# A change to a kernel

A Trainium2 kernel in raw Bass. Each change is traced through the code before it is run; then its result is given, and at the end why.

## The inputs

From the reference program:

~~~python
D_MODEL = 1024
BATCH = 1
SEQ = 256
DEPTH = 1
MEM_LEN = 256
D_MIX = D_MODEL
SSD_DIM = D_MIX // 2
SSD_HEAD_DIM = 64
SSD_HEADS = SSD_DIM // SSD_HEAD_DIM
SSD_GROUPS = 2
SSD_STATE = 64
CONV_K = 4
CHUNK = 128
SB_DIM = D_MIX - SSD_DIM
SB_HEAD_DIM = 64
SB_HEADS = SB_DIM // SB_HEAD_DIM
Q_BLOCK = 128
XA_HEADS = 4
XA_HEAD_DIM = 128
XA_DIM = XA_HEADS * XA_HEAD_DIM
D_FF = 4 * D_MODEL
EPS = 1e-5
GN = SSD_GROUPS * SSD_STATE
CONV_DIM = SSD_DIM + 2 * GN
IN_DIM = SSD_DIM + CONV_DIM + SSD_HEADS + 3 * SB_DIM
DEPTH_2 = 2
N_MIXERS = 2
N_CONV_LAYERS = (DEPTH_2 + N_MIXERS - 1) // N_MIXERS
N_NSA_LAYERS = DEPTH_2 // N_MIXERS
CONV_WIDTH = 31
N_HEADS = 16
HEAD_DIM = 64
N_KV = 4
GROUP = N_HEADS // N_KV
ROT_DIM = HEAD_DIM // 4
ROPE_THETA = 500000.0
CMP_LEN = 32
CMP_STRIDE = 16
CMP_HIDDEN = 256
SEL_LEN = 64
SEL_TOPK = 16
WINDOW = 512
D_FF_2 = 2816
FFN_CONV_WIDTH = 3
EPS_2 = 1e-6
PROJ_SIZES = (N_HEADS * HEAD_DIM,) + (N_KV * HEAD_DIM,) * 6 + (3 * N_HEADS,)
def setup_inputs(seed=0):
    out = dict(first_inputs(seed))
    for name, value in second_inputs(seed + 1).items():
        if name != "x":
            out[name + "_2"] = value
    return out
def setup_inputs(seed=0):
    import zlib
    import numpy as np
    out = dict(_drawn_inputs(seed))
    spreads = {}
    factors = {'conv_b': 3.416,
     'ssd_norm_g': 4.237,
     'sb_norm_g': 4.076,
     'norm_xa_g': 8.0,
     'norm_mem_g': 8.0,
     'norm_ff_g': 3.09,
     'conv_b_pw1_2': 3.88,
     'conv_ln_b_2': 4.075,
     'nsa_q_norm_2': 8.0,
     'nsa_kc_norm_2': 8.0,
     'nsa_ks_norm_2': 8.0,
     'nsa_kw_norm_2': 8.0,
     'nsa_pe_k_2': 8.0,
     'ffn_b_dw_2': 4.377}
    for name, (base, spread) in spreads.items():
        noise = np.random.default_rng([zlib.crc32(name.encode()), seed]).standard_normal(out[name].shape)
        drawn = base * np.exp(spread * noise) if base else spread * noise
        out[name] = __import__('jax').numpy.asarray(drawn.astype(out[name].dtype))
    for name, factor in factors.items():
        out[name] = (out[name] * factor).astype(out[name].dtype)
    return out
~~~

## The kernel

This version passes the check below. Parts that the changes do not touch are left out, as marked.

~~~python
from contextlib import ExitStack
import numpy as np
import concourse.bass as bass
from concourse import mybir
P = 128
T = 256
TT = T // P
D = 1024
KD = D // P
CH = 1024
RAW = 6
SPL = 4
AHEAD = 3
# ... lines 14 to 17 left out
CONV_W = 31
QUADS = 6
OWN = CONV_W - 4 * QUADS
EARLY = 3
STACKED = T + 4 * (QUADS - 1)
UPS = 4
# ... lines 24 to 31 left out
LAYERS = [("xbc", 6), ("q", 4), ("k", 4), ("z", 4), ("v", 4), ("mem_k", 4), ("mem_v", 4), ("w_out", 8),
          ("xq", 4), ("xo", 4), ("ff", 2 * FF_TILES), ("pw1", 16), ("pw2", 8), ("ffn0", 3 * UP_TILES),
          ("nsa_kc", 2), ("nsa_vc", 2), ("nsa_ks", 2), ("nsa_kw", 2), ("nsa_q", 2),
          ("ck_w1", 4), ("cv_w1", 4), ("nsa_q2", 6), ("nsa_v", 4), ("nsa_out", 8), ("ffn1", 3 * UP_TILES)]
START = {}
_n = 0
for _name, _count in LAYERS:
    START[_name] = _n
# ... lines 40 to 43 left out
VECTORS = [("mix_g", 8), ("conv_w", 24), ("conv_b", 6), ("d_skip", 4), ("ssd_g", 4), ("sb_g", 4), ("xa_g", 8),
           ("mem_g", 8), ("ff_g", 8), ("final_g", 8), ("mix2_g", 16), ("ffn2_g", 16), ("b_pw1", 16),
           ("w_dw", 8 * 4 * QUADS), ("w_own", 8 * OWN), ("b_dw", 8), ("ln_g", 8), ("ln_b", 8), ("b_pw2", 8),
# ... lines 47 to 70 left out
NORMS = ["mix", "mem", "ssd", "sb", "xa", "ff", "mix2_0", "final", "ln", "ffn2_0", "mix2_1", "ffn2_1"]
# ... lines 72 to 79 left out
PREPS = ["mix", "xa", "ff", "mix2_0", "ffn2_0", "mix2_1", "ffn2_1"]
PREP = {n: i for i, n in enumerate(PREPS)}
GAIN = {"mix": "mix_g", "xa": "xa_g", "ff": "ff_g", "mix2_0": "mix2_g", "mix2_1": "mix2_g",
        "ffn2_0": "ffn2_g", "ffn2_1": "ffn2_g"}
GY_BASE = {"mem": 0, "mixer": 8, "pw2": 16}
Y_BASE = {"mem": 0, "mixer": 8, "xa": 16, "pw2": 20, "nsa": 28}
SUMMED = ["mem", "xa", "ffn2_0", "ffn2_1"]
def program(nc, x_d, mem_d, stream_d, vec_d, const_d, small_d, out_d):
    stack = ExitStack()
    with stack:
# ... lines 90 to 92 left out
        def sem(name):
            if name not in sems:
                sems[name] = stack.enter_context(nc.semaphore(name))
            return sems[name]
        X = sb("X", [P, KD, T])
        G = sb("G", [P, KD, T])
        GY = sb("GY", [P, KD, T])
        SQ = sb("SQ", [P, KD, T])
        sb("shift", [P, 432])
        XH, XL = sb("XH", [P, KD, T], F32R), sb("XL", [P, KD, T], F32R)
        YH, YL = sb("YH", [P, KD, T], F32R), sb("YL", [P, KD, T], F32R)
        sb("shift_back", [P, 80])
        WR = sb("WR", [P, RAW, CH])
        WH, WL = sb("WH", [P, SPL, CH], F32R), sb("WL", [P, SPL, CH], F32R)
        VEC = sb("VEC", [P, N_VEC])
        CON = sb("CON", [P, N_CONST])
        SML = sb("SML", [P, N_SMALL])
        sb("keep_places", [P, 136])
        LNV = sb("LNV", [P, T])
        RS = sb("RS", [P, T])
        RS2 = sb("RS2", [P, T])
        SSUM = sb("SSUM", [P, T])
        ONES = sb("ONES", [P, P])
        EPS = sb("EPS", [P, 2])
        RST = sb("RST", [P, TT])
        def group(specs):
            inner = ExitStack()
            got = {n: sb(n, s, dt, inner) for n, s, dt in specs}
            inner.close()
            return got
        A = group([("XP", [P, 6, T + 4], F32), ("CV", [P, 6, T], F32), ("XB", [P, 6, T], F32),
                   ("ZT", [P, 4, T], F32), ("QT", [P, 4, T], F32), ("KT", [P, 4, T], F32),
                   ("V", [P, TT, 512], F32), ("MEM", [P, KD, T], F32),
                   ("MK", [P, 4, T], F32), ("MV", [P, TT, 512], F32),
                   ("DTR", [P, TT, 8], F32), ("DT", [P, TT, 8], F32), ("DTE", [P, TT, 8], F32), ("AN", [P, TT, 8], F32),
                   ("EAL", [P, 8], F32), ("ABC", [P, TT, 8, P], F32), ("MM0", [P, 8, P], F32),
                   ("BT", [P, P], F32),
                   ("CBM", [P, 4, P], F32), ("ACL", [P, 3, 8], F32), ("DS", [P, 8], F32), ("DSX", [P, 12], F32)])
        XP, CV, XB, ZT, QT, KT, V, MEM = (A[n] for n in ("XP", "CV", "XB", "ZT", "QT", "KT", "V", "MEM"))
        MK, MV, DTR, DT, DTE, AN, EAL = (A[n] for n in ("MK", "MV", "DTR", "DT", "DTE", "AN", "EAL"))
        ABC, BT = (A[n] for n in ("ABC", "BT"))
        CE = SQ[:, 4:6, :].rearrange("p k (h l) -> p (k h) l", h=2)
        MM = (A["MM0"], ABC[:, 1])
        SEG = (CV[:, 0:4, :].rearrange("p k (h l) -> p (k h) l", h=2),
               XP.rearrange("p k t -> p (k t)")[:, 0:1024].rearrange("p (h l) -> p h l", h=8))
        EA = ABC[:, 0]
        XC = MEM[:, 4:8, :].rearrange("p k t -> p (k t)").rearrange("p (a n) -> p a n", a=2)
        XCD = CV[:, 4:6, :].rearrange("p k t -> p (k t)")
        CBM, ACL, DS, DSX = (A[n] for n in ("CBM", "ACL", "DS", "DSX"))
        ST = SQ[:, 7]
        SBE = MEM[:, 0:4, :].rearrange("p k t -> p (k t)").rearrange("p (a n) -> p a n", a=2)
        SBP = G[:, 2:8, :].rearrange("p k t -> p (k t)").rearrange("p (a n) -> p a n", a=4)
# ... lines 145 to 151 stand in the diff
        PICK_BOTH, PICK_FIRST = CX[:, 2, 0:P], CX[:, 2, P:2 * P]
        G12, EPS12 = CX[:, 3, 0:KD], CX[:, 3, KD:KD + 1]
        C = group([("GU", [P, 2, T], F32), ("UH", [P, 2, T], F32R), ("UL", [P, 2, T], F32R),
                   ("TA", [P, 2, T], F32), ("AP_", [P, 2, T + 2], F32), ("CA", [P, 2, T], F32),
                   ("SA", [P, 2, T], F32), ("VA", [P, 2, T], F32)])
        GU, UH, UL, TA, APD, CA, SA, VA = (C[n] for n in ("GU", "UH", "UL", "TA", "AP_", "CA", "SA", "VA"))
        E = group([("HS", [P, 6, 2, T], F32),
                   ("QN", [P, 8, T], F32), ("QP", [P, 8, T], F32), ("KN", [P, 2, T], F32), ("KR", [P, 4, T], F32),
                   ("KCV", [P, 4, T], F32), ("CBUF", [P, 2, 4, T], F32),
                   ("NV", [P, TT, 512], F32), ("GT", [P, TT, 48], F32), ("RSN", [P, TT], F32),
                   ("ZF", [P, 2, 16, 60], F32),
                   ("H1T", [P, 2, T], F32), ("H1", [P, 2, 60], F32), ("KB", [P, 2, P], F32),
                   ("KC", [P, 60], F32), ("KS", [P, 2, 60], F32), ("VB", [P, 2, P], F32), ("GQ8", [P, 2], F32),
                   ("CM", [P, 4, 32], F32),
                   ("RM", [P, 3, 2, 4], F32), ("RM3", [P, 3, 2, 3], F32), ("RG", [P, 3, 2, 3], F32),
                   ("IDR", [P, P], F32R), ("NCR", [P, 2, P], F32R)])
        acc = stack.enter_context(nc.psum_tensor("acc", [P, 2, 512], F32))
        big = stack.enter_context(nc.psum_tensor("big", [P, 4, 512], F32))
        mis = stack.enter_context(nc.psum_tensor("mis", [P, 2, 512], F32))
        raw_loaded = [sem(f"raw_loaded{i}") for i in range(RAW)]
        w_high, w_low, w_used = sem("w_high"), sem("w_low"), sem("w_used")
        acc_free = sem("acc_free")
        x_ready, xh_ready, xl_ready = sem("x_ready"), sem("xh_ready"), sem("xl_ready")
        gy_ready, yh_ready, yl_ready = sem("gy_ready"), sem("yh_ready"), sem("yl_ready")
        sq_ready, nps_ready, rstd_ready = sem("sq_ready"), sem("nps_ready"), sem("rstd_ready")
        dve_chain, act_chain, pool_chain = sem("dve_chain"), sem("act_chain"), sem("pool_chain")
        def vec(name, i=0):
            return VEC[:, VCOL[name] + i:VCOL[name] + i + 1]
        def gain(name, k):
            if name == "mix2_0":
                return G12[:, k:k + 1]
            return vec(GAIN[name], 8 * int(name[-1]) + k if name[-2] == "_" else k)
        def x_count(name, k):
            return 8 * (PREP[name] - 1) + k + 1
        def con(name, a=0, b=None):
            w = dict(CONSTS)[name]
            return CON[:, CCOL[name] + a:CCOL[name] + (w if b is None else b)]
        def small(name):
            return SML[:, SCOL[name]:SCOL[name] + dict(SMALLS)[name]]
        last_chunk = N_CHUNKS
        TILE = {}
        n = 0
        for name, count in [("xbc", 6), ("q", 4), ("k", 4), ("z", 4), ("v", 2), ("mem_k", 4), ("mem_v", 2),
                            ("w_out", 8), ("xq", 4), ("ff", FF_TILES), ("pw1", 16), ("pw2", 8),
                            ("ffn0", 2 * UP_TILES), ("nsa_kc", 2), ("nsa_vc", 2), ("nsa_ks", 2), ("nsa_kw", 2),
                            ("nsa_q", 2), ("ck_w1", 1), ("cv_w1", 1), ("nsa_q2", 6), ("nsa_v", 2), ("nsa_out", 8), ("ffn1", 2 * UP_TILES)]:
# ... lines 198 to 203 left out
        class Chain:
            def __init__(self, eng, sem_):
                self.eng, self.sem, self.base, self.k, self.turn, self.per = eng, sem_, 0, 0, None, 0
            def add(self, ins):
# ... lines 208 to 213 left out
            def link(self, ins):
                self.eng.wait_ge(self.sem, self.add(ins))
# ... lines 216 to 227 left out
            def to(self, n):
                while self.issued < min(n, last_chunk):
                    self.one(0, 0, self.issued)
                    self.issued += 1
# ... lines 232 to 264 left out
        ZH, ZL = (y.rearrange("p k t -> p (k t)")[:, 0:1920].rearrange("p (s b n) -> p s b n", s=2, b=16)
                  for y in (YH, YL))
# ... lines 267 to 446 left out
        def act_nsa(act, ch, sp, rstd):
# ... lines 448 to 479 left out
            for n in range(NORMED + 1):
# ... lines 481 to 492 left out
                if n == 3:
# ... lines 494 to 496 left out
                    for tt in range(TT):
                        last = ch.add(act.activation(GT[:, tt], big[:, 3, 64 * tt:64 * tt + 48], ACT.Exp,
# ... lines 499 to 511 left out
            for i in range(STEPS + 5):
                if i < STEPS:
# ... lines 514 to 516 left out
                    for e in range(2):
                        for tt, (a, b) in ((1, (0, T)), (0, (T, P + T))):
# ... lines 519 to 521 left out
                            if (e, tt) != (1, 0):
                                ch.add(ins)
# ... lines 524 to 533 left out
                if i >= 6 and i % 2 == 0:
                    j = (i - 6) // 2
                    act.wait_ge(sem("at_o"), 2 * j + 2)
                    act.activation(YH[:, j], acc[:, j % 2, 0:T], ACT.Copy).then_inc(yh_ready, 1)
        def dve_nsa(dve, ch, sp, used, scaled, rstd_done):
            link = ch.link
            link(dve.tensor_scalar(GQ8[:, 0:1], vec("q_g"), 0.125, None, ALU.mult))
# ... lines 541 to 548 left out
            def normed(n):
                dve.wait_ge(sem("hrs_done"), n + 1)
                x = KN[:, n % 2] if n < 4 else QN[:, n - 4]
                g = vec("ks_g") if n < 2 else vec("kw_g") if n < 4 else GQ8[:, 0:1]
                dve.scalar_tensor_tensor(x, QR[:, n % 2], g, RH[:, n % 2], ALU.mult, ALU.mult).then_inc(sem("hqn_done"), 1)
            def rotated(n):
# ... lines 555 to 561 left out
                if n < 4:
                    dve.wait_ge(sem("hrot_read"), n + 1)
                    dve.tensor_tensor(KR[:, n], T1[:, n % 2], T2[:, n % 2], ALU.add).then_inc(sem("kr_done"), 1)
            def positions(kv):
                dve.wait_ge(sem(f"cbuf_loaded{kv}"), 64)
                pe_ = "pe_k" if kv == 0 else "pe_v"
                for a in range(2):
                    x = CBUF[:, kv, :, 16 * a:16 * a + 240].rearrange("p g (n b two) -> p b g n two", b=8, two=2)[:, :, :, :, 0]
                    v = VEC[:, VCOL[pe_] + 8 * a:VCOL[pe_] + 8 * a + 8].unsqueeze(2).unsqueeze(2).broadcast_to([P, 8, 4, N_CMP])
                    last = ch.add(dve.tensor_tensor(ZF[:, kv, 8 * a:8 * a + 8, :].rearrange("p b (g n) -> p b g n", g=4),
                                                    x, v, ALU.add))
# ... lines 573 to 586 left out
            def hidden_turned():
# ... lines 588 to 590 left out
                ch.add(dve.tensor_copy(H1[:, :, :], h1[:, 0, :, 0:60]))
                for s_ in range(2):
                    for ht in range(2):
# ... lines 594 to 596 left out
                        last = ch.add(dve.tensor_copy(o, x))
# ... lines 598 to 605 left out
            def compressed_keys():
                dve.wait_ge(sem("kc_rs"), 1)
                dve.wait_ge(sem("kc_copied"), 1)
                for s_ in range(2):
                    for e in range(2):
                        h, g = slice(64 * e, 64 * e + 64), 2 * s_ + e
                        dve.scalar_tensor_tensor(KB[h, s_, 16 * e:16 * e + N_CMP], KC[h, 15 * g:15 * g + 15], vec("kc_g")[h],
# ... lines 613 to 654 left out
            dve.tensor_tensor(by_tile, big[:, 0:2, 0:T].rearrange("p t (h n) -> p t h n", h=16)[:, :, :, 0:N_CMP],
                              mask("cmp_neg"), ALU.add).then_inc(sem("sc_read"), 1)
# ... lines 657 to 664 left out
            def compressed_softmax():
                dve.wait_ge(sem("sc_exp"), 1)
                link(dve.tensor_tensor(by_tile, by_tile, mask("cmp_01"), ALU.mult))
                link(dve.tensor_reduce(CM[:, 1, :], s_all, AX, ALU.add))
# ... lines 669 to 676 left out
            for i in range(STEPS + 5):
# ... lines 678 to 694 left out
                if i >= 6 and i % 2 == 0:
                    j = (i - 6) // 2
                    dve.wait_ge(yh_ready, Y_BASE["nsa"] + j + 1)
                    dve.tensor_tensor(YL[:, j], acc[:, j % 2, 0:T], YH[:, j].bitcast(F32), ALU.subtract).then_inc(yl_ready, 1)
        def pool_nsa(pool):
            for x in (KB[:, :, :], HREP[:, :, :, :], PC[:, :, :]):
                pool.memset(x, 0.0).then_inc(sem("nsa_zeros"), 1)
            for n in range(4, NORMED):
                pool.wait_ge(sem("hrot_read"), n + 1)
                pool.tensor_tensor(QP[:, n - 4], T1[:, n % 2], T2[:, n % 2], ALU.add).then_inc(sem("hp_done"), 1)
# ... lines 705 to 750 left out
        def _(pe):
# ... lines 752 to 785 left out
            def tile(c, t, hi, lo, base=None, slot=None, bank=None, first=False, norm=None, out=None, middle=None):
                slot = c % SPL if slot is None else slot
                bank = t % 2 if bank is None else bank
                chunk_ready(c)
                if not first:
                    acc_ready(t)
                for k in range(KD):
                    if base is not None:
                        pe.wait_ge(base[0], base[1] + k + 1)
                    ins = three(acc[:, bank, 0:T] if out is None else out, slot, k * P, hi[:, k], lo[:, k], k == 0,
                                k == KD - 1)
                    if k == KD - 1:
                        ins.then_inc(w_used, 1)
                    if norm is not None:
                        sum_square(norm, k)
                    if middle is not None and k == 3:
                        middle()
# ... lines 803 to 831 left out
            for c in range(len(FRONT)):
                tile(c, c, XH, XL, base=xl0 if c == 0 else None, first=c < 2, norm="mix" if c == 0 else None)
# ... lines 834 to 849 left out
            def mem_key(j):
                tile(START["mem_k"] + j, TILE["mem_k"] + j, YH, YL, base=(yl_ready, Y_BASE["mem"]) if j == 0 else None)
# ... lines 852 to 925 left out
            token_part(START["mem_v"], TILE["mem_v"], YH, YL, 0)
# ... lines 927 to 944 left out
            def value_half(n):
                token_part(START["mem_v"], TILE["mem_v"], YH, YL, n // 2, halves=[n % 2])
            def out_bank(j):
                return acc[:, (TILE["w_out"] + j) % 2, 0:T] if j < 2 else big[:, j - 2, 0:T]
            def out_part(js, ks):
# ... lines 950 to 953 left out
                for k in ks:
                    pe.wait_ge(yl_ready, Y_BASE["mixer"] + k + 1)
                    for j in js:
                        ins = three(out_bank(j), (START["w_out"] + j) % SPL, k * P, YH[:, k], YL[:, k], k == 0, k == KD - 1)
# ... lines 958 to 987 left out
            for j in range(4, KD):
                pe.wait_ge(x_ready, x_count("xa", j - 4 if j < 6 else j - 2))
                tile(START["w_out"] + j, TILE["w_out"] + j, YH, YL, first=True)
# ... lines 991 to 1015 left out
            def wide(c, slot, uh, ul, first, last):
                chunk_ready(c)
                for m in range(KD):
                    o = big[:, m // 2, (m % 2) * T:(m % 2) * T + T]
                    ins = three(o, slot, m * P, uh, ul, first and m % 2 == 0, last)
# ... lines 1021 to 1023 left out
            def xa_project(h):
                pe.wait_ge(yl_ready, Y_BASE["xa"] + h + 1)
                wide(START["xo"] + h, (START["xo"] + h) % SPL, YH[:, h], YL[:, h], h == 0, h == XA_HEADS - 1)
            for i in range(XA_HEADS):
                tile(START["xq"] + i, TILE["xq"] + i, XH, XL, base=(xl_ready, 8 * PREP["xa"]) if i == 0 else None,
                     first=True, out=big[:, i, 0:T])
# ... lines 1030 to 1066 left out
            pe.wait_ge(u_low, FF_TILES)
            wide(C0 + 2 * FF_TILES - 1, (C0 + 2 * FF_TILES - 1) % SPL, UH[:, (FF_TILES - 1) % 2], UL[:, (FF_TILES - 1) % 2], False, True)
            def two_tiles():
                chunk_ready(START["pw1"] + 1)
                pe.wait_ge(sem("x_res"), 2)
                for k in range(KD):
                    pe.wait_ge(xl_ready, 8 * PREP["mix2_0"] + k + 1)
                    for i in range(2):
                        ins = three(big[:, i, 0:T], (START["pw1"] + i) % SPL, k * P, XH[:, k], XL[:, k], k == 0,
                                    k == KD - 1)
                        if k == KD - 1:
                            ins.then_inc(w_used, 1)
            def sums_of_both():
                pe.wait_ge(sem("both_consts"), 4)
                for k in range(KD):
                    pe.wait_ge(sq_ready, SQ_BASE["final"] + k + 1)
                    h = 64 * (k % 2)
                    ins = pe.matmul(mis[h:h + 64, 0, 0:T], G1S[:, k, :], SQ[:, k], start=k < 2, stop=k >= KD - 2,
                                    skip_group_check=True)
                ins.then_inc(sem("both_sums"), 1)
            def pick_both():
                pe.wait_ge(sem("picks"), 8)
                pe.wait_ge(sem("both_copied"), 1)
                pe.matmul(mis[:, 0, 0:T], PICK_BOTH, SSUM[:, :], start=True, stop=True,
                          skip_group_check=True).then_inc(nps_ready, 1)
                pe.matmul(mis[:, 1, 0:T], PICK_FIRST, SSUM[:, :], start=True, stop=True,
                          skip_group_check=True).then_inc(nps_ready, 1)
            def gated(j):
                for i in (2 * j, 2 * j + 1):
                    tile(START["pw1"] + i, TILE["pw1"] + i, XH, XL, first=j == 1, middle=pick_both if i == 2 else None)
            def taps(j):
                pe.wait_ge(sem(f"stacked{j % UPS}"), 64 * (j // UPS + 1))
                pe.wait_ge(sem("diagonals"), 2 * j + 2)
                if j >= 4:
                    pe.wait_ge(sem("cx_whole"), j - 3)
                for m in range(QUADS):
                    for g in range(4):
                        ins = pe.matmul(big[32 * g:32 * g + 32, j % 4, 0:T], DG[:, j, g * QUADS + m, :],
                                        STK[:, j % UPS, g, 4 * m:4 * m + T], start=m == 0, stop=m == QUADS - 1,
                                        skip_group_check=True)
                ins.then_inc(sem("taps_ps"), 1)
            def sum_features(j):
                pe.wait_ge(sem("cx_whole"), j + 1)
                return pe.matmul(mis[:, 1, 0:T], ONES[:, :], CX[:, j], start=j == 0, stop=j == KD - 1,
                                 skip_group_check=True)
            two_tiles()
# ... lines 1113 to 1123 stand in the diff
            sum_features(KD - 2)
            acc_ready(TILE["pw2"] + 1)
            idle_passes(TILE["pw2"], 6)
            sum_features(KD - 1).then_inc(sem("mean_ps"), 1)
            idle_passes(TILE["pw2"], 6)
            sum_squares("ln")
            idle_passes(TILE["pw2"], 18)
            for j in range(EARLY):
                chunk_ready(START["pw2"] + j)
            for k in range(KD):
                pe.wait_ge(yl_ready, Y_BASE["pw2"] + k + 1)
                for j in range(EARLY):
                    ins = three(big[:, j, 0:T], (START["pw2"] + j) % SPL, k * P, YH[:, k], YL[:, k], k == 0, k == KD - 1)
                    if k == KD - 1:
                        ins.then_inc(w_used, 1)
            for j in range(EARLY, KD):
                tile(START["pw2"] + j, TILE["pw2"] + j, YH, YL, first=j < 6, out=big[:, j, 0:T] if j < 4 else None)
            def ffn(i):
                C0, T0 = START[f"ffn{i}"], TILE[f"ffn{i}"]
                base_u = FF_TILES + i * UP_TILES
                tile(C0, T0, XH, XL, base=(xl_ready, 8 * PREP[f"ffn2_{i}"]))
                summed_squares(f"ffn2_{i}")
                even_products(C0 + 1, 12)
                tile(C0 + 1, T0 + 1, XH, XL)
                def step(c, tl, uc, cs, ts, us, first):
                    tile(c, tl, XH, XL, slot=cs % SPL, bank=ts % 2)
                    tile(c + 1, tl + 1, XH, XL, slot=(cs + 1) % SPL, bank=(ts + 1) % 2)
                    pe.wait_ge(u_low, uc)
                    wide(c + 2, (cs + 2) % SPL, UH[:, us % 2], UL[:, us % 2], first, False)
                for t, js in turns_of_up(pe):
                    cs, ts, us = C0 + 3 * js - 1, T0 + 2 * js, base_u + js
                    step(plus(t, 12, cs), plus(t, 8, ts), plus(t, 4, us), cs, ts, js - 1, js == 1)
                pe.wait_ge(u_low, base_u + UP_TILES)
                c = C0 + 3 * UP_TILES - 1
                wide(c, c % SPL, UH[:, (UP_TILES - 1) % 2], UL[:, (UP_TILES - 1) % 2], False, True)
            ffn(0)
            pe_nsa(pe, tile, token_part, three, rstd_columns, chunk_ready, acc_ready)
            pe.wait_ge(yl_ready, Y_BASE["nsa"] + KD - 1)
            for j in range(KD):
                tile(START["nsa_out"] + j, TILE["nsa_out"] + j, YH, YL, base=(yl_ready, Y_BASE["nsa"]) if j == 0 else None)
            ffn(1)
        @block.scalar
        def _(act):
            ch = Chain(act, act_chain)
            link = ch.link
            def high(turn, per, cs):
                act.wait_ge(raw_loaded[cs % RAW], plus(turn, 16 * per // RAW, 16 * (cs // RAW + 1)))
                if cs >= SPL:
                    act.wait_ge(w_used, plus(turn, per, cs - SPL + 1))
                act.activation(WH[:, cs % SPL], WR[:, cs % RAW], ACT.Copy).then_inc(w_high, 1)
            sp = Splitter(high)
            def prep_one(name, k):
                if name == "mix":
                    act.wait_ge(sem(f"x_loaded{k // 2}"), 16)
                else:
                    act.wait_ge(x_ready, x_count(name, k))
                act.activation(XH[:, k], X[:, k], ACT.Copy, scale=gain(name, k)).then_inc(xh_ready, 1)
                act.activation(SQ[:, k], X[:, k], ACT.Square).then_inc(sq_ready, 1)
            def prep(name):
                for k in range(KD):
                    prep_one(name, k)
            def rstd(name, out):
                act.wait_ge(nps_ready, NORM[name] + 1)
                e = EPS[:, int(NORM[name] > NORM["final"]):int(NORM[name] > NORM["final"]) + 1]
                if name == "mix2_0":
                    e = EPS12
                held = MU if name == "final" else LNV
                link(act.activation(held[:, :], mis[:, int(name == "final"), 0:T], ACT.Ln, bias=e, scale=1.0 / NORM_DIM.get(name, D)))
                act.activation(out[:, :], held[:, :], ACT.Exp, scale=-0.5).then_inc(rstd_ready, 1)
            def y_high(stage, k):
                act.wait_ge(gy_ready, GY_BASE[stage] + k + 1)
                act.activation(YH[:, k], GY[:, k], ACT.Copy).then_inc(yh_ready, 1)
# ... lines 1196 to 1293 left out
            def xa_exp(h):
                act.wait_ge(sem("xa_nm"), h + 1)
                for tt in range(TT):
                    ch.add(act.activation(SEG_P(h)[:, tt, :], XS(h)[:, tt * T:tt * T + T], ACT.Exp,
# ... lines 1298 to 1303 left out
            def xa_high(h):
                act.wait_ge(sem("xa_o"), h + 1)
                act.activation(YH[:, h], XO(h), ACT.Copy).then_inc(yh_ready, 1)
# ... lines 1307 to 1342 left out
                    act.wait_ge(sem("x_res"), k // 2 + 1)
                act.activation(XH[:, k], X[:, k], ACT.Copy, scale=gain("mix2_0", k)).then_inc(xh_ready, 1)
            for k in range(KD):
                act.activation(SQ[:, k], X[:, k], ACT.Square).then_inc(sq_ready, 1)
            sp.to(START["pw1"] + 1 + AHEAD)
            act.wait_ge(sem("both_sums"), 1)
            act.activation(SSUM[:, :], mis[:, 0, 0:T], ACT.Copy).then_inc(sem("both_copied"), 1)
            sp.to(START["pw1"] + 2 + AHEAD)
            rstd("mix2_0", RS)
            rstd("final", RS2)
            def stack_shifts(j):
                act.wait_ge(sem("up_ready"), j + 1)
                if j >= UPS:
                    act.wait_ge(sem("taps_ps"), j - UPS + 1)
                for g in range(4):
                    x = UPAD[32 * g:32 * g + 32, j % UPS, 0:STACKED]
                    shifts = bass.AP(x.tensor, x.offset, [list(x.ap[0]), [1, 4], [1, STACKED]])
                    act.dma_start(STK[:, j % UPS, g, :], shifts).then_inc(sem(f"stacked{j % UPS}"), 16)
            C0 = START["pw1"]
            def gate(j):
                act.wait_ge(acc_free, TILE["pw1"] + 2 * j + 1)
                act.activation(SG[:, j % 2], SG[:, j % 2], ACT.Sigmoid,
                               bias=vec("b_pw1", 2 * j)).then_inc(sem("gate_done"), 1)
            gate(0)
            gate(1)
            sp.to(C0 + 3 + AHEAD)
            stack_shifts(0)
            sp.to(C0 + 5 + AHEAD)
            stack_shifts(1)
            for j in range(2, 8):
                sp.to(C0 + 2 * j + 1 + AHEAD)
                gate(j)
                sp.to(C0 + 2 * j + 3 + AHEAD)
                stack_shifts(j)
            sp.to(START["pw2"] + EARLY + 1)
            act.preload_act_table_set("natural_log_exp_and_others")
            for k in range(KD):
                act.wait_ge(sem("cx_centred"), k + 1)
                act.activation(SQ[:, k], CX[:, k], ACT.Square).then_inc(sq_ready, 1)
            rstd("ln", RS2)
            for k in range(KD):
                act.wait_ge(gy_ready, GY_BASE["pw2"] + k + 1)
                silu = ch.add(act.activation(GY[:, k], GY[:, k], ACT.Silu, bias=vec("ln_b", k), scale=vec("ln_g", k)))
                if k >= 1:
                    act.wait_ge(act_chain, silu - 1)
                    act.activation(YH[:, k - 1], GY[:, k - 1], ACT.Copy).then_inc(yh_ready, 1)
# ... lines 1389 to 1395 stand in the diff
                base_u, base_s = FF_TILES + i * UP_TILES, i * UP_TILES
                def silu(turn, js):
                    act.wait_ge(sem("fconv_done"), plus(turn, 4, base_s + js + 1))
                    act.activation(SA[:, js % 2], CA[:, js % 2], ACT.Silu).then_inc(sem("fsilu_done"), 1)
                act.preload_act_table_set("natural_log_exp_and_others")
                sp.to(C0 + 1 + AHEAD)
                rstd(f"ffn2_{i}", RS)
                silu(0, 0)
                u_split(0, 0, base_u)
                sp.to(C0 + 2 + AHEAD)
                for t, js in turns_of_up(act):
                    cs = C0 + 3 * js - 1
                    if isinstance(t, int):
                        sp.to(cs + 2 + AHEAD)
                        silu(0, js)
                        u_split(0, 0, base_u + js)
                        sp.to(cs + 3 + AHEAD)
                    else:
                        sp.in_loop(t, 12, cs + 3)
                        sp.in_loop(t, 12, cs + 4)
                        silu(t, js)
                        u_split(t, 4, base_u + js)
                        sp.in_loop(t, 12, cs + 5)
                        if js == 1 + UP_STEPS:
                            sp.ran(12 * UP_TURNS)
            ffn(0)
            sp.to(START["nsa_kc"] + AHEAD)
            prep("mix2_1")
            act_nsa(act, ch, sp, rstd)
            for j in range(KD):
                sp.to(START["nsa_out"] + j + 1 + AHEAD)
                prep_one("ffn2_1", j)
            ffn(1)
        @block.vector
        def _(dve):
            ch = Chain(dve, dve_chain)
            link = ch.link
            def low(turn, per, cs):
                dve.wait_ge(w_high, plus(turn, per, cs + 1))
                dve.tensor_tensor(WL[:, cs % SPL], WR[:, cs % RAW], WH[:, cs % SPL].bitcast(F32),
                                  ALU.subtract).then_inc(w_low, 1)
            sp = Splitter(low)
            def x_low(name, k, done=None):
                dve.wait_ge(xh_ready, 8 * PREP[name] + k + 1)
                if done is not None:
                    dve.sem_inc(done, 1)
# ... lines 1442 to 1449 left out
            def add_square(name, k, before=[0]):
# ... lines 1451 to 1455 left out
                ins = dve.tensor_tensor(SSUM[:, :], SQ[:, 0] if k == 1 else SSUM[:, :], SQ[:, k], ALU.add)
                if k < KD - 1:
                    before[0] = ch.add(ins)
                else:
                    ins.then_inc(sem("ssum_ready"), 1)
            def residual(ts, k, name):
                dve.tensor_tensor(X[:, k], acc[:, ts % 2, 0:T], X[:, k], ALU.add).then_inc(x_ready, 1)
            def after_residual(k, name):
                if k > 0:
                    add_square(name, k - 1)
                x_low(name, k, done=acc_free)
                if k == KD - 1:
                    add_square(name, k)
# ... lines 1469 to 1478 left out
            def conv_in(j):
                x = lambda i: XP[:, j, i:i + T]
                w = lambda i: vec("conv_w", 4 * j + i)
                link(dve.tensor_scalar(CV[:, j], x(0), w(0), vec("conv_b", j), ALU.mult, ALU.add))
                for i in range(1, 4):
                    ins = dve.scalar_tensor_tensor(CV[:, j], x(i), w(i), CV[:, j], ALU.mult, ALU.add)
# ... lines 1485 to 1504 left out
            def memory_in(k):
                dve.scalar_tensor_tensor(GY[:, k], MEM[:, k], vec("mem_g", k), RS2[:, :], ALU.mult,
# ... lines 1507 to 1522 left out
            for tt in range(TT):
                ins = dve.scalar_tensor_tensor(DTR[:, tt], mis[:, 1, tt * 8:tt * 8 + 8], RST[:, tt:tt + 1],
                                               VEC[:, VCOL["dt_bias"]:VCOL["dt_bias"] + 8], ALU.mult, ALU.add)
# ... lines 1526 to 1530 left out
            link(dve.scalar_tensor_tensor(DT[:, :, :], DTR[:, :, :], 0.0, DTE[:, :, :], ALU.max, ALU.add))
# ... lines 1532 to 1573 left out
            def softplus(h):
# ... lines 1575 to 1578 left out
                link(dve.scalar_tensor_tensor(s, big[:, h % 4, 0:384], 0.0, SBE[:, h % 2, 0:384],
                                              ALU.max, ALU.add))
# ... lines 1581 to 1604 left out
            for p in range(4):
                dve.scalar_tensor_tensor(XP[:, p, 0:T], XB[:, p], vec("d_skip", p),
                                         big[:, 2 + p // 2, (p % 2) * T:(p % 2) * T + T], ALU.mult,
                                         ALU.add).then_inc(sem("y_read"), 1)
# ... lines 1609 to 1645 left out
            for k in range(4):
                if k == 2:
                    softplus(7)
                dve.scalar_tensor_tensor(GY[:, k], YS(k), vec("ssd_g", k), RS2[:, :], ALU.mult,
# ... lines 1650 to 1663 left out
            def sb_low(k):
                dve.wait_ge(yh_ready, Y_BASE["mixer"] + k + 1)
                dve.tensor_tensor(YL[:, k], GY[:, k], YH[:, k].bitcast(F32), ALU.subtract).then_inc(yl_ready, 1)
            for k in range(4, KD):
                dve.scalar_tensor_tensor(GY[:, k], OS[:, k - 4], vec("sb_g", k - 4), RS2[:, :], ALU.mult,
# ... lines 1669 to 1673 left out
            def mixer_residual(j):
                used(START["w_out"] + j)
                if j in (2, 3):
                    dve.tensor_tensor(X[:, j], big[:, j - 2, 0:T], X[:, j], ALU.add).then_inc(x_ready, 1)
# ... lines 1678 to 1681 left out
            for j in range(2):
                sp.to(START["w_out"] + j + 2 + AHEAD)
                after_residual(j, "xa")
            mixer_residual(2)
            mixer_residual(3)
            after_residual(2, "xa")
            for j in range(4, KD):
                mixer_residual(j)
                sp.to(START["w_out"] + j + AHEAD)
                after_residual(j - 1, "xa")
            for j in range(KD - 2, KD):
                sp.to(START["w_out"] + j + 2 + AHEAD)
            after_residual(KD - 1, "xa")
            def add_wide(c, layer, ready, count=1, norm=None):
# ... lines 1696 to 1698 left out
                for b in range(4):
# ... lines 1700 to 1704 left out
                    dve.tensor_tensor(x, big[:, b, :], x, ALU.add).then_inc(ready, count)
# ... lines 1706 to 1718 left out
            def xa_low(h):
                dve.wait_ge(yh_ready, Y_BASE["xa"] + h + 1)
                dve.tensor_tensor(YL[:, h], XO(h), YH[:, h].bitcast(F32), ALU.subtract).then_inc(yl_ready, 1)
# ... lines 1722 to 1742 left out
            add_wide(START["xo"] + XA_HEADS - 1, 0, x_ready, 2, norm="ff")
# ... lines 1744 to 1751 left out
            C0 = START["ff"]
            sp.to(C0 + AHEAD)
            rstd_done("ff")
            for j in range(2):
                used(C0 + j)
                hidden(0, 0, j)
                sp.to(C0 + 2 + j + AHEAD)
            with dve.Fori(0, 4) as t:
                for u in range(6):
                    j = 2 + u
                    sp.in_loop(t, 12, C0 + 2 * j + 2)
                    used(C0 + 2 * j - 1, t, 12)
                    hidden(t, 6, j)
                    sp.in_loop(t, 12, C0 + 2 * j + 3)
            sp.ran(48)
            for j in range(26, FF_TILES):
                sp.to(C0 + 2 * j + 0 + AHEAD)
                used(C0 + 2 * j - 1)
                hidden(0, 0, j)
                sp.to(C0 + 2 * j + 1 + AHEAD)
                if j < 30:
                    h = 32 * (j - 26)
                    dve.memset(PICK_BOTH[h:h + 32], (EPS2, 1.0)[j % 2] / 32).then_inc(sem("picks"), 1)
                    dve.memset(PICK_FIRST[h:h + 32], (1.0, 0.0)[j % 2] / 32).then_inc(sem("picks"), 1)
            sp.to(START["pw1"] + AHEAD - 1)
            dve.wait_ge(sem("both_consts"), 4)
            add_wide(C0 + 2 * FF_TILES - 1, 1, sem("x_res"), norm="mix2_0")
            sp.to(START["pw1"] + 1 + AHEAD)
            dve.memset(UPAD[:, :, 0:CONV_W - 1], 0.0)
            sp.to(START["pw1"] + 2 + AHEAD)
            rstd_done("mix2_0")
            def first_block_out(k):
                dve.scalar_tensor_tensor(X[:, k], X[:, k], vec("final_g", k), RS2[:, :], ALU.mult,
                                         ALU.mult).then_inc(x_ready, 1)
            def gate_half(j):
                used(START["pw1"] + 2 * j)
                scaled(SG[:, j % 2], TILE["pw1"] + 2 * j, wait=False, of=big[:, 0, 0:T] if j == 0 else None)
            def value_half(j):
                used(START["pw1"] + 2 * j + 1)
                scaled(AT[:, j % 2], TILE["pw1"] + 2 * j + 1, wait=False, of=big[:, 1, 0:T] if j == 0 else None)
            def gated(j):
                dve.wait_ge(acc_free, TILE["pw1"] + 2 * j + 2)
                dve.wait_ge(sem("gate_done"), j + 1)
                if j >= UPS:
                    dve.wait_ge(sem(f"stacked{j % UPS}"), 64 * (j // UPS))
                dve.scalar_tensor_tensor(UPAD[:, j % UPS, CONV_W - 1:CONV_W - 1 + T], AT[:, j % 2], vec("b_pw1", 2 * j + 1), SG[:, j % 2],
                                         ALU.add, ALU.mult).then_inc(sem("up_ready"), 1)
# ... lines 1799 to 1813 stand in the diff
            rstd_done("final")
            for k in range(3):
                first_block_out(k)
            gated(0)
            value_half(1)
            gated(1)
            sp.to(START["pw1"] + 3 + AHEAD)
            first_block_out(3)
            first_block_out(4)
            for j in range(2, KD):
                gate_half(j)
                if j == 2:
# ... lines 1826 to 1843 stand in the diff
            for k in range(KD):
                dve.tensor_tensor(CX[:, k], CX[:, k], MU[:, :], ALU.subtract).then_inc(sem("cx_centred"), 1)
            sp.to(START["pw2"] + EARLY + 1)
            rstd_done("ln")
            for k in range(KD):
                dve.tensor_tensor(GY[:, k], CX[:, k], RS2[:, :], ALU.mult).then_inc(gy_ready, 1)
# ... lines 1850 to 1862 stand in the diff
                def step(turn, js, ca):
                    def w(q):
                        col = VCOL["fconv"] + 4 * (i * UP_TILES + js) + q
                        return VEC[:, col:col + 1] if isinstance(turn, int) else VEC[:, bass.ds(turn * 16 + col, 1)]
                    per_c, per_t = 12, 8
                    s = js % 2
                    if not isinstance(turn, int):
                        sp.in_loop(turn, 12, ca + 3)
                    elif js > 0:
                        sp.to(ca + 1 + AHEAD)
                    used(ca, turn, per_c)
                    scaled(APD[:, s, 2:2 + T], T0 + 2 * js, turn, per_t)
                    ch.link(dve.tensor_scalar(CA[:, s], APD[:, s, 0:T], w(0), w(3), ALU.mult, ALU.add))
                    ch.link(dve.scalar_tensor_tensor(CA[:, s], APD[:, s, 1:1 + T], w(1), CA[:, s], ALU.mult, ALU.add))
                    dve.scalar_tensor_tensor(CA[:, s], APD[:, s, 2:2 + T], w(2), CA[:, s], ALU.mult,
                                             ALU.add).then_inc(sem("fconv_done"), 1)
                    if not isinstance(turn, int):
                        sp.in_loop(turn, 12, ca + 4)
                    elif js > 0:
                        sp.to(ca + 2 + AHEAD)
                    used(ca + 1, turn, per_c)
                    scaled(VA[:, s], T0 + 2 * js + 1, turn, per_t)
                    dve.wait_ge(sem("fsilu_done"), plus(turn, 4, base_s + js + 1))
                    dve.wait_ge(u_low, plus(turn, 4, base_u + js - 1))
                    dve.tensor_tensor(GU[:, s], VA[:, s], SA[:, s], ALU.mult).then_inc(gu_ready, 1)
                    if js == 0:
                        sp.to(ca + 2 + AHEAD)
                    else:
                        if isinstance(turn, int):
                            sp.to(ca + 3 + AHEAD)
                        else:
                            sp.in_loop(turn, 12, ca + 5)
                sp.to(C0 + 1 + AHEAD)
                rstd_done(f"ffn2_{i}")
                step(0, 0, C0)
                for t, js in turns_of_up(dve, ch, 8):
                    step(t, js, C0 + 3 * js - 1)
                    if not isinstance(t, int) and js == 1 + UP_STEPS:
                        sp.ran(12 * UP_TURNS)
                if i == 0:
                    add_wide(C0 + 3 * UP_TILES - 1, 2, x_ready, 2, norm="mix2_1")
                else:
                    add_wide(C0 + 3 * UP_TILES - 1, 3, sem("result"))
            dve.memset(APD[:, :, 0:2], 0.0)
            ffn(0)
            sp.to(START["nsa_kc"] + AHEAD)
            dve_nsa(dve, ch, sp, used, scaled, rstd_done)
            for j in range(KD):
                used(START["nsa_out"] + j)
                residual(TILE["nsa_out"] + j, j, "ffn2_1")
                after_residual(j, "ffn2_1")
# ... lines 1914 to 1917 left out
        def _(pool):
# ... lines 1919 to 1927 left out
            def y_low(stage, k):
                pool.wait_ge(yh_ready, Y_BASE[stage] + k + 1)
                pool.tensor_tensor(YL[:, k], GY[:, k], YH[:, k].bitcast(F32), ALU.subtract).then_inc(yl_ready, 1)
# ... lines 1931 to 2008 left out
def kernel(**inputs):
# ... lines 2010 to 2055 left out
    columns = {
# ... lines 2057 to 2063 left out
        "w_dw": stacked(a["conv_w_dw_2"][0]), "w_own": taps(a["conv_w_dw_2"][0][4 * QUADS:], 8), "b_dw": _features(a["conv_b_dw_2"][0], 8),
# ... lines 2065 to 2091 left out
~~~

## The check

Each version is built for the chip and then run in the instruction-level simulator with its race detector on. The run must end, and the outputs must be finite and agree with the reference within bounds. A version can fail by a data race, a semaphore race, a deadlock, NaN or inf, wrong values, a read of memory that it has not written, or a refusal by the build. The simulator fills memory that was never written with NaN and refuses most reads of bytes that still belong to an earlier tile.

## Change 1, to the kernel above

~~~diff
--- before.py
+++ after.py
@@ -145,7 +145,7 @@
         SBW = CV[:, 0:6, :].rearrange("p k t -> p (k t)").rearrange("p (a n) -> p a n", a=4)
         OS = QT
         B = group([("SG", [P, 2, T], F32), ("AT", [P, 2, T], F32), ("UP", [P, UPS, T + CONV_W - 1], F32),
-                   ("CX", [P, KD, T], F32), ("MU", [P, T], F32), ("CD", [P, 2, T], F32), ("STK", [P, UPS, 4, STACKED], F32),
+                   ("CX", [P, KD, T], F32), ("MU", [P, T], F32), ("CD", [P, 3, T], F32), ("STK", [P, UPS, 4, STACKED], F32),
                    ("DG", [P, KD, 4 * QUADS, 32], F32)])
         SG, AT, UPAD, CX, MU, CD, STK, DG = (B[n] for n in ("SG", "AT", "UP", "CX", "MU", "CD", "STK", "DG"))
         G1S = CX[:, 0:2, :].rearrange("p k t -> p (k t)").rearrange("p (k n) -> p k n", n=64)
@@ -1113,11 +1113,10 @@
             sums_of_both()
             acc_ready(TILE["pw1"] + 1)
             gated(1)
+            gated(2)
             for j in range(KD):
                 if j < KD - 3:
-                    gated(j + 2)
-                if j == KD - 4:
-                    gated(KD - 1)
+                    gated(j + 3)
                 taps(j)
                 if j >= 2:
                     sum_features(j - 2)
@@ -1389,7 +1388,7 @@
             act.wait_ge(act_chain, silu)
             act.activation(YH[:, KD - 1], GY[:, KD - 1], ACT.Copy).then_inc(yh_ready, 1)
             for j in range(KD):
-                sp.to(START["pw2"] + j + 1 + AHEAD)
+                sp.to(START["pw2"] + j + 2 + AHEAD)
                 prep_one("ffn2_0", j)
             def ffn(i):
                 C0 = START[f"ffn{i}"]
@@ -1799,15 +1798,17 @@
             def own_taps(j, first, stop):
                 for n in range(first, stop):
                     i = 4 * QUADS + n
-                    x, w, o = UPAD[:, j % UPS, i:i + T], vec("w_own", OWN * j + n), CD[:, j % 2]
+                    x, w, o = UPAD[:, j % UPS, i:i + T], vec("w_own", OWN * j + n), CD[:, j % 3]
                     if n == 0:
                         dve.wait_ge(sem("up_ready"), j + 1)
+                        if j >= 3:
+                            dve.wait_ge(sem("cx_whole"), j - 2)
                         link(dve.tensor_scalar(o, x, w, vec("b_dw", j), ALU.mult, ALU.add))
                     else:
                         link(dve.scalar_tensor_tensor(o, x, w, o, ALU.mult, ALU.add))
             def conv_out(j):
                 dve.wait_ge(sem("taps_ps"), j + 1)
-                dve.tensor_tensor(CX[:, j], big[:, j % 4, 0:T], CD[:, j % 2], ALU.add).then_inc(sem("cx_whole"), 1)
+                dve.tensor_tensor(CX[:, j], big[:, j % 4, 0:T], CD[:, j % 3], ALU.add).then_inc(sem("cx_whole"), 1)
             gate_half(0)
             value_half(0)
             gate_half(1)
@@ -1826,18 +1827,17 @@
                     for k in range(5, KD):
                         first_block_out(k)
                 sp.to(START["pw1"] + 2 * j + 1 + AHEAD)
-                if 3 <= j < KD - 1:
-                    conv_out(j - 3)
-                if j < KD - 1:
-                    own_taps(j - 2, 0, 4)
+                if j >= 4:
+                    conv_out(j - 4)
+                own_taps(j - 2, 0, 4)
                 sp.to(START["pw1"] + 2 * j + 2 + AHEAD)
                 value_half(j)
                 gated(j)
-                if j < KD - 1:
-                    own_taps(j - 2, 4, OWN)
-            for j in range(KD - 4, KD):
-                if j > KD - 4:
-                    own_taps(j, 0, OWN)
+                own_taps(j - 2, 4, OWN)
+            own_taps(KD - 2, 0, OWN)
+            conv_out(4)
+            own_taps(KD - 1, 0, OWN)
+            for j in range(5, KD):
                 conv_out(j)
             dve.wait_ge(sem("mean_ps"), 1)
             link(dve.tensor_scalar(MU[:, :], mis[:, 1, 0:T], 1.0 / D, None, ALU.mult))
@@ -1850,13 +1850,22 @@
             for k in range(KD):
                 dve.wait_ge(yh_ready, Y_BASE["pw2"] + k + 1)
                 dve.tensor_tensor(YL[:, k], GY[:, k], YH[:, k].bitcast(F32), ALU.subtract).then_inc(yl_ready, 1)
-            for j in range(KD):
+            def pointwise_residual(j):
                 used(START["pw2"] + j)
                 t = TILE["pw2"] + j
                 dve.scalar_tensor_tensor(X[:, j], big[:, j, 0:T] if j < 4 else acc[:, t % 2, 0:T], vec("b_pw2", j), X[:, j], ALU.add,
                                          ALU.add).then_inc(x_ready, 1)
+            for j in range(EARLY):
+                pointwise_residual(j)
+            sp.to(START["pw2"] + 2 + AHEAD)
+            after_residual(0, "ffn2_0")
+            for j in range(EARLY, KD):
+                pointwise_residual(j)
+                sp.to(START["pw2"] + j + AHEAD)
+                after_residual(j - 2, "ffn2_0")
+            for j in range(KD - 2, KD):
+                sp.to(START["pw2"] + j + 2 + AHEAD)
                 after_residual(j, "ffn2_0")
-                sp.to(START["pw2"] + j + 1 + AHEAD)
             def ffn(i):
                 C0, T0 = START[f"ffn{i}"], TILE[f"ffn{i}"]
                 base_u, base_s = FF_TILES + i * UP_TILES, i * UP_TILES
~~~

### Trace

1. The hunks in order.
   - Group B: `CD` grows from 2 to 3 slots of T floats, +1024 bytes per partition. `STK` and `DG` move up by 1024.
   - PE: `gated(2)` moves ahead of the tap loop. The loop now issues `gated(j + 3)` for j = 0..4, touching `acc`, `w_used` and `acc_free`.
   - ACT: during pw2, `sp.to` reaches one chunk further before each `prep_one("ffn2_0", j)`.
   - DVE: `own_taps` and `conv_out` use `j % 3`, and own taps from j = 3 wait on `cx_whole`.
   - DVE: `conv_out` is delayed to `j - 4` inside the gate loop, and the tail is rearranged.
   - DVE: the pw2 residuals run ahead of their `after_residual` calls, touching X, `x_ready`, `acc_free` and the weight split order.

2. Does the layout still hold? B by bytes: SG 2048, AT 2048, UP 4576, CX 8192, MU 1024, CD 3072, STK 17152, DG 24576, total 62688. Group E sums to 66864 and is the larger, so B does not raise the maximum. DG ends at 62688 instead of 61664, and E's `KB` spans about 61,800 to 62,850, a new overlap. `pool.memset` of KB has no wait before it within `pool_nsa`. Where `pool_nsa` is called is left out. The printed PE order puts `ffn(0)` between the taps and the nsa stage, but Pool's order is unseen, so this point carries no finding.

3. Can a CD slot be overwritten while live? `own_taps(3)` uses slot 0, last read by `conv_out(0)`. DVE issues that at gate iteration 4, and `own_taps(3)` runs at iteration 5 behind `cx_whole >= 1`. `own_taps(6)` (slot 0) waits for 4, and conv_outs 0..3 were issued earlier. `own_taps(7)` (slot 1) waits for 5, and `conv_out(4)` stands just before it. Pending slots before that conv_out are 4→1, 5→2, 6→0, all different. The read after write is covered because each own tap goes through `link`. The slots close.

4. Can UPAD be overwritten early? `gated(4)` writes slot 0. `own_taps(0)` finished at iteration 2, and the shift DMAs are covered by `stacked0 >= 64`. `gated(7)` writes slot 3: `own_taps(3)` finished at iteration 5 and `stacked3 >= 64` is waited. A value of 64 is four DMAs times 16, the full count that the Trainium skill (DMA page) requires. This closes.

5. Does moving the pw1 tiles ahead of the taps cycle? PE order is gated 2, 3, taps 0, gated 4, taps 1, and so on.
   - gated(3), chunks 6 and 7: ACT's `sp.to(C0+5+AHEAD)` covers chunks below C0+8 and needs chunks 2 and 3 used. DVE splits them by iteration 2.
   - gated(4), chunks 8 and 9: they need chunks 4 and 5 used. DVE has chunk 9 at iteration 3, `sp.to(C0+10)`, without needing taps.
   - DVE iteration 4: `gate_half(4)` needs PE past taps(0), whose `stacked0` shifts ACT issued early. Then `conv_out(0)` needs `taps_ps >= 1`, already met.
   - Last: taps(7) waits `cx_whole >= 4`, given by `conv_out(3)` at iteration 7. `sum_features(4)` waits 5, given by `conv_out(4)`, which needs only taps(4). ACT's `stack_shifts(7)` needs `taps_ps >= 4`, and taps(3) precedes gated(7).
   No cycle here.

6. Do taps overwrite `big` banks too early? taps(0) writes bank 0, read by `gate_half(0)`. Before it, PE passes gated(3), whose tile waits cover the releases of tiles 0 and 1. taps(4) waits `cx_whole >= 1`, so bank 0 has been read by `conv_out(0)`. These accesses have an order. Constants held in CX blocks 0 to 3 are overwritten no earlier than before, and `conv_out` also follows a `taps_ps` wait from PE. This closes.

7. Who returns `acc_free` in pw2? `residual` and `pointwise_residual` increment only `x_ready`. The increment is in `x_low`: `dve.wait_ge(xh_ready, ...)`, then `dve.sem_inc(done, 1)`, with `done=acc_free` from `after_residual`. So after `after_residual(k)` the count is T+k+1, with T = `TILE["pw2"]`. The count takes in all eight outputs, including those in `big`.

8. What does `acc_ready(t)` require? Its body is left out, but printed uses fix its scale. `gate(j)` waits `acc_free >= TILE["pw1"] + 2*j + 1` for the release of tile 2j, so releasing tile t gives t+1. A tile using bank t%2 must wait for tile t-2, which is `acc_free >= t - 1`. `nsa_out` agrees: its tile 2 follows `after_residual(0)`, count T+1. In pw2, tiles 4 and 5 carry `first=j < 6` and skip the wait. Tiles 6 and 7 do not: tile 6 needs T+5, meaning `after_residual(4)`. Any smaller threshold would count only the releases of tiles before tile 4.

9. The pw2 residual section, first trips. `pointwise_residual` 0, 1, 2 read the early `big` outputs. `sp.to(pw2+5)` splits chunk 4, with slot 0 released by the early group. ACT has it from `sp.to(pw2+5)` at its j = 0. Then `after_residual(0)`: `acc_free` = T+1.
   - j=3: residual 3 from `big[:, 3]`, split up to chunk 5, `after_residual(1)`: T+2.
   - j=4: residual 4 from acc, split up to chunk 6, `after_residual(2)`: T+3.
   - j=5: residual 5, split up to chunk 7, `after_residual(3)`: T+4.
   ACT supplies `xh_ready` for k = 0..3. Its split of chunk 7 waits for chunk 3 to be used, which tile 3 provides. No stop so far.

10. j=6: DVE calls `pointwise_residual(6)`, which begins with `used(START["pw2"] + 6)`. That waits for the last matmul of tile 6, since `w_used` is incremented at k == KD-1. PE, in tile 6, stands at `acc_ready(T+6)` before any matmul, needing T+5, with the count at T+4. The missing increment is in `after_residual(4)`, which DVE issues only after `pointwise_residual(6)` and the following `sp.to`. DVE waits for PE and PE waits for DVE.

11. Can another engine supply the increment? ACT can run `prep_one` 4 and 5 after `x_ready`, but these increment `xh_ready` and `sq_ready`. At its j = 6, `sp.to(pw2+11)` asks for chunk 10, which waits for chunk 6 to be used, so ACT blocks too. The old loop called `after_residual(4)` straight after residual 4 and had no such cycle. The w_out section uses a delayed scheme too, but there PE passes `first=True` and waits on `x_ready`, which the residual itself increments. The pw2 tiles 6 and 7 keep the `acc_free` wait, and no hunk changes their `first=j < 6`.

12. Weighing. The tap and gate rearrangement holds in order and slots. The KB/DG overlap depends on unseen Pool order and would come later. The cycle at pw2 tile 6 is met on every schedule, with the hidden `acc_ready` body as the only remaining doubt. The forecast is a hang: PE waits on `acc_free` and DVE waits on `w_used`.

Verdict before the run: it deadlocks (chance of passing: 4 in 100).

### Result

The version deadlocked.

~~~text
DeadlockException: Deadlock detected!
simulate(): machine quiescent with 47 timeline(s) still parked — deadlock:
  core 0 I-10503: parked on SemWait { wait: SyncWait { sync_type: semaphore, id: 230, ant_name: Some("u_high"), wait_mode: sem_ge_imm, wait_value: Some(33), wait_reg: None }, receive_overhead_ns: 35 }
  core 0 I-10695: parked on SemWait { wait: SyncWait { sync_type: semaphore, id: 107, ant_name: Some("w_low"), wait_mode: sem_ge_reg, wait_value: None, wait_reg: Some("SP_tmp_94") }, receive_overhead_ns: 0 }
  core 0 I-3263: parked on SemWait { wait: SyncWait { sync_type: semaphore, id: 109, ant_name: Some("acc_free"), wait_mode: sem_ge_imm, wait_value: Some(91), wait_reg: None }, receive_overhead_ns: 29 }
[cut]
~~~

## Trying a fix

Step 10 found it: `acc_free` 91 is T+5 with T = 86, tile 6's wait, while DVE, stuck in `used(START["pw2"] + 6)`, has given only 90. A repair can issue `after_residual(4)` before `pointwise_residual(6)`, and 5 before 7; shortening DVE's lag keeps PE's bank guard.

~~~diff
--- before.py
+++ after.py
@@ -1860,9 +1860,10 @@
             sp.to(START["pw2"] + 2 + AHEAD)
             after_residual(0, "ffn2_0")
+            after_residual(1, "ffn2_0")
             for j in range(EARLY, KD):
                 pointwise_residual(j)
                 sp.to(START["pw2"] + j + AHEAD)
-                after_residual(j - 2, "ffn2_0")
-            for j in range(KD - 2, KD):
+                after_residual(j - 1, "ffn2_0")
+            for j in range(KD - 1, KD):
                 sp.to(START["pw2"] + j + 2 + AHEAD)
                 after_residual(j, "ffn2_0")
~~~

Trip 5 now raises `acc_free` to 91 before `used` for tile 6, and trip 6 raises it to 92 for tile 7. Each block is still finished once, in order, and the splits end at `START["pw2"] + 12`. ACT's furthest split before `prep_one(k)` needs only chunk k used. The main remaining risk is the `KB`/`DG` overlap; the parked `u_high` wait for 33 suggests that Pool likely reaches its nsa part only after the taps. Chance of passing: 88 in 100.

The patched version passed the check.

The run confirms that issuing the releases one residual behind ends the hang, a cure; the patched version was not run on a chip. PE's bank guard stays. Given up are one residual of DVE's two-residual delay and the separate `sp.to` to `START["pw2"] + 11` between `after_residual(5)` and `after_residual(6)`; the split to `START["pw2"] + 12` still stands between the last two calls. T = 86 and Pool's order rest on left-out lines. No other place needs mending; no hunk was tested alone.

## Why change 1 failed

The deciding rule comes from the code: an increment placed behind a wait on its own consumer never arrives. The earlier kernel was protected because it called `after_residual(j)` directly after each residual. The same waits would hang a chip (not run), which the Trainium skill's page on hangs calls an unsatisfiable set of semaphore waits.

The trace in hindsight. The forecast was right. Step 10 decided it, with steps 7 and 8 supplying the counts; the run bears out the threshold T+5, which rested on the left-out `acc_ready` body.

Step 2 is false in "STK 17152" and "total 62688": `STACKED` is 256 + 20 = 276, so STK is 17664 and B is 63200, still below E's 66864. "DG ends at 62688 instead of 61664" should be 63200 instead of 62176. Hence "a new overlap" with `KB` is false: KB starts at about 61,800 and was already overlapped; the newly covered bytes reach through the rest of KB and through `KC` into `KS`.

Step 9's "slot 0" holds only counted from pw2's start; 126 + 4 = 130 gives slot 2, if `FF_TILES` is 32.

The patched version keeps the new layout and tap order, which settles those doubts for the simulator only.

To carry over. When bookkeeping that carries a release, here `acc_free` inside `after_residual`, is delayed behind later residuals, check for each later tile that the release it waits for is issued before the consumer's wait on that same tile.
